# A change to a kernel

A Trainium2 kernel in raw Bass. Each change is traced through the code before it is run; then its result is given, and at the end why.

## The inputs

From the reference program:

~~~python
D_MODEL = 1024
BATCH = 1
SEQ = 512
DEPTH = 1
N_MEM = 256
XATTN_HEADS = 4
XATTN_HEAD_DIM = D_MODEL // XATTN_HEADS
D_FF = 2816
GLA_HEADS = 4
GLA_DK = 64
GLA_DV = 128
GLA_KEY_W = GLA_HEADS * GLA_DK
GLA_VAL_W = GLA_HEADS * GLA_DV
GATE_RANK = 16
GATE_TAU = 16.0
CHUNK = 64
CONV_W = 512
CONV_K = 3
D_MIX = GLA_VAL_W + CONV_W
EPS = 1e-6
IN_SPLITS = (GLA_KEY_W, GLA_KEY_W, GLA_VAL_W, GLA_VAL_W, GATE_RANK, GATE_RANK,
             CONV_W, CONV_W, CONV_W)
D_IN = sum(IN_SPLITS)
DEPTH_2 = 2
N_MIXERS = 2
N_META = 16
N_HEADS = 16
QK_NOPE_DIM = 64
QK_ROPE_DIM = 32
QK_HEAD_DIM = QK_NOPE_DIM + QK_ROPE_DIM
V_HEAD_DIM = 64
Q_LORA_RANK = 384
KV_LORA_RANK = 256
ROPE_THETA = 10000.0
Q_BLOCK = 128
POOL_WINDOWS = (2, 4, 8, 16)
N_POOL_GROUPS = len(POOL_WINDOWS)
POOL_GROUP_DIM = D_MODEL // N_POOL_GROUPS
CONV_WIDTH = 3
NORM_EPS = 1e-6
N_MLA_LAYERS = len(range(0, DEPTH_2, N_MIXERS))
N_POOL_LAYERS = DEPTH_2 - N_MLA_LAYERS
_drawn_inputs = setup_inputs
def setup_inputs(seed=0):
    out = dict(first_inputs(seed))
    for name, value in second_inputs(seed + 1).items():
        if name != "x":
            out[name + "_2"] = value
    return out
def setup_inputs(seed=0):
    import zlib
    import numpy as np
    out = dict(_drawn_inputs(seed))
    spreads = {}
    factors = {'ffn1_norm': 3.031,
     'gla_norm': 5.481,
     'conv_b': 3.444,
     'xattn_norm': 8.0,
     'mem_norm': 7.861,
     'ffn2_norm': 5.431,
     'ffn_conv_b_2': 5.291}
    for name, (base, spread) in spreads.items():
        noise = np.random.default_rng([zlib.crc32(name.encode()), seed]).standard_normal(out[name].shape)
        drawn = base * np.exp(spread * noise) if base else spread * noise
        out[name] = __import__('jax').numpy.asarray(drawn.astype(out[name].dtype))
    for name, factor in factors.items():
        out[name] = (out[name] * factor).astype(out[name].dtype)
    return out
~~~

## The kernel

This version passes the check below. Parts that the changes do not touch are left out, as marked.

~~~python
from contextlib import ExitStack
import numpy as np
import concourse.bass as bass
from concourse import mybir
F32 = mybir.dt.float32
F32R = mybir.dt.float32r
U32 = mybir.dt.uint32
ALU = mybir.AluOpType
ACT = mybir.ActivationFunctionType
AX = mybir.AxisListType
P = 128
D = 1024
KD = D // P
S1 = 512
META = 16
S2 = S1 + META
CW = S2 // 2
F = 2816
FT = F // P
PARTS = ((0, 8), (8, 8), (16, 6))
EPS = 1e-6
MEM = 256
# ... lines 23 to 25 left out
MH, NOPE, ROPE, VD = 16, 64, 32, 64
# ... lines 27 to 32 left out
C_ID, C_ONE, C_MF, C_MB, C_NEG, C_NEGM, C_DUP, C_ROPE, C_COR, C_RST = 0, 128, 256, 384, 512, 640, 656, 784, 1312, 1376
# ... lines 34 to 70 left out
class Signal:
    def __init__(self, sem):
        self.sem = sem
        self.order = {}
        self.done = 0
# ... lines 76 to 81 left out
    def inc(self, ins, key):
        self.done += 1
        assert self.order[key] == self.done, (key, self.done)
        ins.then_inc(self.sem, 1)
    def wait(self, eng, key):
        eng.wait_ge(self.sem, self.order[key])
# ... lines 88 to 99 left out
def program(nc, ctx, A, out):
    def sb(name, shape, dt=F32, scope=ctx):
        return scope.enter_context(nc.sbuf_tensor(name, shape, dt))
    def sem(name):
        return ctx.enter_context(nc.semaphore(name))
    X = sb("X", [P, KD, S2])
# ... lines 106 to 108 left out
    w_hi = sb("w_hi", [P, SPLIT, SLOT], F32R)
    w_lo = sb("w_lo", [P, SPLIT, SLOT], F32R)
    const = sb("const", [P, C_END])
    cols = sb("cols", [P, len(GROUP_ROWS), P])
    acc = sb("acc", [P, S2])
# ... lines 114 to 120 stand in the diff
    def column(name, index, tile, n=1):
        for g, group in enumerate(GROUP_ROWS):
            at = 0
            for nm, ix, rows in group:
                if nm == name and ix == index:
# ... lines 126 to 134 left out
    M = sb("M", [P, KD, S2], scope=ffn_scope)
# ... lines 136 to 177 left out
    m_ms = sb("m_ms", [P, MEM + 2], scope=xat)
    m_sd = sb("m_sd", [P, MEM + 2], scope=xat)
    m_rn = sb("m_rn", [P, MEM + 2], scope=xat)
    m_rt = sb("m_rt", [P, MEM + 2], scope=xat)
# ... lines 182 to 188 left out
    mla = ExitStack()
# ... lines 190 to 215 left out
    PS = [ctx.enter_context(nc.psum_tensor(f"PS{i}", [P, 2, 512], F32)) for i in range(4)]
# ... lines 217 to 220 left out
    unit_read = sem("unit_read")
    x_hi = sem("x_hi")
    x_lo = sem("x_lo")
    sq_done = sem("sq_done")
    acc_done = sem("acc_done")
    norm_sum = sem("norm_sum")
    norm_ms = sem("norm_ms")
    norm_sd = sem("norm_sd")
# ... lines 229 to 236 left out
    post_added = sem("post_added")
# ... lines 238 to 244 left out
    act_step = sem("act_step")
    pool_step = sem("pool_step")
    x_ready = Signal(sem("x_ready"))
# ... lines 248 to 250 left out
    act_mix = Signal(sem("act_mix"))
    dve_mix = Signal(sem("dve_mix"))
    pe_x = Signal(sem("pe_x"))
    act_x = Signal(sem("act_x"))
    dve_x = Signal(sem("dve_x"))
# ... lines 256 to 307 left out
    PHASE = {}
    def phase(name, segs):
        PHASE[name] = sum(4 * s.count if isinstance(s, Loop) else 1 for s in SEGS)
# ... lines 311 to 319 left out
    FLAT = []
# ... lines 321 to 326 left out
    NUNITS = len(FLAT)
# ... lines 328 to 383 left out
    def hi_to(act, n):
        while hi_next[0] <= min(n, NUNITS - 1):
            act_hi(act, hi_next[0], 0, FLAT[hi_next[0]])
            hi_next[0] += 1
    def psv(pair, blk):
        return PS[pair][:, 0, :] if blk == 1 else PS[pair][:, :, 0:CW]
# ... lines 390 to 395 left out
    def xt(m, blk):
        return X[:, m, META:S2] if blk == 1 else X[:, m, 0:S2]
    def hi(m, blk):
        return XHI[:, m, 0:width(blk)]
    def lo(m, blk):
        return XLO[:, m, 0:width(blk)]
    def pe_unit(pe, n, it, u, ahi, alo, outs, ready=None, cols0=0, signal=True, wait=True):
        if wait:
            if n >= 4 or not (isinstance(it, int) and it == 0):
                pe.wait_ge(unit_read, later(n, it, -3))
            pe.wait_ge(lo_done, later(n, it, 1))
        s = n % SPLIT
        for k in range(u.kt):
            if ready:
                ready(k)
            c0 = k * u.cols + cols0
            wh, wl = w_hi[:, s, c0:c0 + P], w_lo[:, s, c0:c0 + P]
            for ps, c, w in outs:
                nc.tensor.matmul(ps, wh, ahi(k)[:, c:c + w], start=(k == 0), stop=False)
            for ps, c, w in outs:
                nc.tensor.matmul(ps, wh, alo(k)[:, c:c + w], start=False, stop=False)
            for ps, c, w in outs:
                ins = nc.tensor.matmul(ps, wl, ahi(k)[:, c:c + w], start=False, stop=(k == u.kt - 1))
        if signal:
            ins.then_inc(unit_summed, 1)
    def outs_of(pair, blk):
        return [(PS[pair][:, c, 0:w], c0, w) for c, c0, w in chunks(blk)]
    def pe_norm(pe, s, pair, blk, source=acc, need=None):
        if need is None:
            pe.wait_ge(acc_done, KD * s + KD)
# ... lines 426 to 431 stand in the diff
            n[0] += 1
            ins.then_inc(sm, 1)
            eng.wait_ge(sm, n[0])
# ... lines 435 to 440 stand in the diff
    def act_loop(act, count, body):
        body(0)
        if count > 2:
            with act.Fori(1, count - 1) as it:
# ... lines 445 to 454 left out
    def first(it):
        return isinstance(it, int) and it == 0
    def act_split(act, d, m, j, blk, gain):
        nc.scalar.activation(hi(m, blk), xt(m, blk), ACT.Identity, scale=gain(m)).then_inc(x_hi, 1)
    def act_square(act, s, m, j, src, w):
        if not (static(m) and KD * s + m < 2):
            act.wait_ge(acc_done, m + (KD * s - 1))
        nc.scalar.activation(sq[:, j % 2, 0:w], src, ACT.Square).then_inc(sq_done, 1)
    def dve_split(dve, d, m, blk, gain):
        dve.wait_ge(x_hi, m + (KD * d + 1))
        nc.vector.scalar_tensor_tensor(lo(m, blk), xt(m, blk), gain(m), hi(m, blk).bitcast(F32), ALU.mult,
                                       ALU.subtract).then_inc(x_lo, 1)
    def dve_acc(dve, s, m, j, w):
        dve.wait_ge(sq_done, m + (KD * s + 1))
        if static(m) and m == 0:
            nc.vector.tensor_copy(acc[:, 0:w], sq[:, 0, 0:w]).then_inc(acc_done, 1)
        else:
            dve.wait_ge(acc_done, m + KD * s)
# ... lines 473 to 487 stand in the diff
        dve.wait_ge(norm_sd, s + 1)
        w += rc
        newton(link, rn[:, 0:w], ms[:, 0:w], rt[:, 0:w], sd[:, 0:w])
    def gain_of(name, index):
# ... lines 492 to 495 left out
    G_POST = [gain_of("norm_mix_post_2", i) for i in range(2)]
    G_FPRE = [gain_of("norm_ffn_pre_2", i) for i in range(2)]
    G_FPOST = [gain_of("norm_ffn_post_2", i) for i in range(2)]
    GROUP_SIZES = [sum(r for _, _, r in group) for group in GROUP_ROWS]
    def act_start(act):
# ... lines 501 to 511 left out
        for k in range(KD):
            x_ready.wait(act, ("x", k))
            act_split(act, D_FFN1, k, k, 1, G_FFN1)
            act_square(act, S_FFN1, k, k, xt(k, 1), S1)
    NDMA = sum(len(g) for g in GROUP_ROWS)
    def pe_start(pe):
# ... lines 518 to 528 left out
        for k in range(KD):
            pair = (k + 2) % 4
            if k == 2:
                pe.wait_ge(cols_ready, len(GROUP_ROWS))
            if k == 3:
                x_ready.wait(pe, "meta")
            if k >= 4:
                x_ready.wait(pe, ("x", k - 4))
            for t in range(S1 // P):
                ins = nc.tensor.transpose(PS[pair][:, 0, t * P:(t + 1) * P], x_in[:, t, k * P:(k + 1) * P], ident)
            turned.inc(ins, ("x", k))
        x_ready.wait(pe, ("x", KD - 1))
    def dve_start(dve):
# ... lines 542 to 545 left out
        turned.wait(dve, "meta")
        x_ready.inc(nc.vector.tensor_copy(X[:, :, 0:META], PS[1][:, 1, 0:KD * META].rearrange("p (k t) -> p k t", k=KD)),
                    "meta")
        for k in range(KD):
            turned.wait(dve, ("x", k))
            x_ready.inc(nc.vector.tensor_copy(xt(k, 1), PS[(k + 2) % 4][:, 0, :]), ("x", k))
            if k:
                dve_split(dve, D_FFN1, k - 1, 1, G_FFN1)
                dve_acc(dve, S_FFN1, k - 1, k - 1, S1)
        dve_split(dve, D_FFN1, KD - 1, 1, G_FFN1)
        dve_acc(dve, S_FFN1, KD - 1, KD - 1, S1)
    def pe_ffn(pe, name, blk, inv, s, d):
        n = PHASE[name]
        n0 = n
# ... lines 560 to 573 stand in the diff
            run_loop(pe, nt // 2, up)
            n += 2 * nt
            def down(it, n=n, f0=f0):
                for j in range(4):
                    ready = None
                    if first(it) and j == 0:
                        ready = lambda k: pe.wait_ge(hid_lo, inv * FT + f0 + k + 1)
                    pe_unit(pe, n + j, it, FLAT[n + j], lambda k: h_hi[:, k, 0:width(blk)],
                            lambda k: h_lo[:, k, 0:width(blk)], outs_of((n + j) % 4, blk), ready)
            run_loop(pe, 2, down)
            n += KD
    def act_ffn(act, name, blk, inv, s, after):
        n = PHASE[name]
        w = width(blk)
        cb = (inv - 2) * FT
        for pi, (f0, nt) in enumerate(PARTS):
            count = nt // 2
            def look(it, n, j, count):
                if static(it):
                    if n + j + 2 + 4 * it < NUNITS:
                        act_hi(act, n + j + 2, it, FLAT[n + j + 2 + 4 * it])
                else:
                    act_hi(act, n + j + 2, it, FLAT[n + (j + 2) % 4])
            def up(it, n=n, pi=pi, f0=f0, count=count):
                for a in range(2):
                    g = (inv * FT + f0 + a) + 2 * it
                    look(it, n, 2 * a, count)
                    if first(it) and pi == 0 and a == 0:
                        act_sqrt(act, s, w)
                    act.wait_ge(unit_read, later(n, it, 2 * a + 1))
                    if blk == 2:
                        f = (f0 + a) + 2 * it
                        nc.scalar.activation(g_conv[:, :], g_buf[:, 2:], ACT.Identity, scale=tap(inv - 2, 2, f),
# ... lines 607 to 612 left out
                    if blk == 2:
                        act.wait_ge(unit_read, later(n, it, 2 * a + 2))
                        nc.scalar.activation(u_conv[:, :], u_buf[:, 2:], ACT.Identity, scale=tap(inv - 2, 2, f + FT),
# ... lines 616 to 620 left out
            def down(it, n=n, pi=pi):
                for j in range(4):
                    look(it, n, j, 2)
                    if pi == len(PARTS) - 1:
# ... lines 625 to 633 left out
    def dve_ffn(dve, link, name, blk, inv, s, after):
# ... lines 635 to 641 left out
        r = sv(rn[:, 0:w], blk)
        n_down = None
        for pi, (f0, nt) in enumerate(PARTS):
            def up(it, n=n, f0=f0):
                for a in range(2):
                    g = (inv * FT + f0 + a) + 2 * it
                    f = (f0 + a) + 2 * it
                    for b, (buf, cv_) in enumerate(((g_buf, g_conv), (u_buf, u_conv))):
                        m = n + 2 * a + b
                        dst = buf[:, 2:2 + w] if blk == 2 else buf[:, 0:w]
                        dve.wait_ge(unit_summed, later(m, it, 1))
                        nc.vector.tensor_tensor(sv(dst, blk), psv(m % 4, blk), r, ALU.mult).then_inc(unit_read, 1)
                        if blk == 2:
# ... lines 655 to 657 left out
                            nc.vector.scalar_tensor_tensor(cv_[:, :], buf[:, 1:1 + w], tap(inv - 2, 1, ft), cv_[:, :],
                                                           ALU.mult, ALU.add).then_inc(conv_mid, 1)
                            dve.wait_ge(conv_mid, ci)
                            nc.vector.scalar_tensor_tensor(cv_[:, :], buf[:, 0:w], tap(inv - 2, 0, ft), cv_[:, :],
                                                           ALU.mult, ALU.add).then_inc(conv_done, 1)
# ... lines 663 to 674 left out
            def down(it, n=n, pi=pi, n_down=n_down):
                for j in range(4):
                    m = j + 4 * it
                    dve.wait_ge(unit_summed, later(n, it, j + 1))
                    ps = psv((n + j) % 4, blk)
                    if pi:
                        dve.wait_ge(unit_read, later(n_down, it, j + 1))
                    if blk == 1:
                        nc.vector.scalar_tensor_tensor(xt(m, 1), ps, 0.5, xt(m, 1), ALU.mult, ALU.add).then_inc(unit_read, 1)
                    elif pi == 0:
                        nc.vector.tensor_copy(sv(M[:, m, :], 2), ps).then_inc(unit_read, 1)
                    else:
                        nc.vector.tensor_tensor(sv(M[:, m, :], 2), ps, sv(M[:, m, :], 2), ALU.add).then_inc(unit_read, 1)
                    if pi == len(PARTS) - 1:
                        after(m, j)
            run_loop(dve, 2, down)
            n_down = n
            n += KD
# ... lines 693 to 714 stand in the diff
            act.wait_ge(post_added, KD * i + k + 1)
# ... lines 716 to 723 stand in the diff
                                          X[:, k, META + t * P:META + (t + 1) * P], ident)
            turned.inc(ins, ("out", t))
    def dve_out(dve):
        for t in range(S1 // P):
# ... lines 728 to 732 left out
    act_mix.declare("abs", "exp", "ln", "eq", "es", "ek", *[("r", j) for j in range(4)], *[("ktc", i) for i in range(4)],
                    *[("tap", j) for j in range(4)],
                    ("osq", 0), ("osq", 1), ("osd", 0), ("osq", 2), ("osd", 1), ("osq", 3), ("osd", 2), ("osd", 3))
# ... lines 736 to 747 left out
    def pe_mixer(pe):
        n = PHASE["mix"]
        H, L = (lambda k: hi(k, 1)), (lambda k: lo(k, 1))
        def unit(j, ready=None):
            pe_unit(pe, n + j, 0, FLAT[n + j], H, L, outs_of((n + j) % 4, 1), ready)
        unit(0, lambda k: pe.wait_ge(x_lo, KD * D_MIX + k + 1))
        pr_ = (n + 3) % 4
        pe.wait_ge(unit_read, n)
        pe_norm(pe, S_MIX, pr_, 1)
        for t in range(4):
            ins = nc.tensor.matmul(PS[pr_][:, 1, t:t + 1], acc[:, t * P:(t + 1) * P], ones[:, 0:1], start=True, stop=True)
        ins.then_inc(norm_sum, 1)
# ... lines 760 to 769 left out
        act_mix.wait(pe, "abs")
# ... lines 771 to 792 left out
        for j in range(4):
            for jj in range(2 if j < 4 else 0):
                unit(13 + 2 * j + jj)
            if j == 0:
                act_mix.wait(pe, ("ktc", 3))
# ... lines 798 to 836 left out
        def output_norm(h):
            act_mix.wait(pe, ("osq", h))
            dve_mix.wait(pe, ("att", 2 if h < 2 else 3))
            pe_mix.inc(nc.tensor.matmul(SIDE[h], ones, osq[h], start=True, stop=True), ("osum", h))
# ... lines 841 to 852 left out
        for j in range(KD):
# ... lines 854 to 856 left out
            pe_unit_order(pe, m, H, L, 1, lambda at: pe.wait_ge(x_lo, KD * D_MIXO + at + 1) if j == 0 else None)
    def pe_unit_order(pe, n, ahi, alo, blk, ready):
        u = FLAT[n]
# ... lines 860 to 862 left out
        for at, k in enumerate(MIXO_ORDER):
            ready(at)
            wh, wl = w_hi[:, s, k * P:(k + 1) * P], w_lo[:, s, k * P:(k + 1) * P]
            for ps, c, w in outs_of(n % 4, blk):
                nc.tensor.matmul(ps, wh, ahi(k)[:, c:c + w], start=(at == 0), stop=False)
                nc.tensor.matmul(ps, wh, alo(k)[:, c:c + w], start=False, stop=False)
                ins = nc.tensor.matmul(ps, wl, ahi(k)[:, c:c + w], start=False, stop=(at == u.kt - 1))
        ins.then_inc(unit_summed, 1)
    osq = [o_sq[:, h % 2, :] for h in range(4)]
    def act_mixer(act):
        n = PHASE["mix"]
        hi_to(act, n + 2)
        dve_mix.wait(act, "gz")
        act.dma_start(gate_w[0:16, 0:256], A["gate_fwd_w"][0]).then_inc(small_in, 16)
        act.dma_start(gate_w[16:32, 256:512], A["gate_bwd_w"][0]).then_inc(small_in, 16)
# ... lines 878 to 884 stand in the diff
            link(nc.scalar.activation(t1[:, i, :], SIDE[i], ACT.Abs, bias=gb[i]))
        dve_mix.wait(act, ("min", 3))
        act_mix.inc(nc.scalar.activation(t1[:, 3, :], SIDE[3], ACT.Abs, bias=gb[3]), "abs")
        act_mix.wait(act, "abs")
        act_mix.inc(nc.scalar.activation(t1[:, :, :], t1[:, :, :], ACT.Exp, scale=-1.0), "exp")
        act_mix.wait(act, "exp")
        act_mix.inc(nc.scalar.activation(t1[:, :, :], t1[:, :, :], ACT.Ln, bias=1.0), "ln")
        hi_to(act, n + 5)
        dve_mix.wait(act, "scan")
        act_mix.inc(nc.scalar.activation(t3[:, :, :], t1[:, :, :], ACT.Exp, scale=1.0 / 16), "eq")
        hi_to(act, n + 6)
        dve_mix.wait(act, "diff")
        link(nc.scalar.activation(dec[:, :, :], tot[:, :, :], ACT.Exp, scale=1.0 / 16))
        act_mix.inc(nc.scalar.activation(t2[:, :, :], t2[:, :, :], ACT.Exp, scale=1.0 / 16), "es")
        act_mix.wait(act, "eq")
        act_mix.inc(nc.scalar.activation(t1[:, :, :], t1[:, :, :], ACT.Exp, scale=-1.0 / 16), "ek")
        hi_to(act, n + 10)
        for j in range(4):
            hi_to(act, n + 9 + j + 2)
            act.wait_ge(unit_read, n + 9 + j + 1)
            act_mix.inc(nc.scalar.activation(r_act[:, j, :], mtmp[:, j % 2, :], ACT.Silu), ("r", j))
        for i in range(4):
            pe_mix.wait(act, ("kt", i))
            act_mix.inc(nc.scalar.activation(kst_tok[:, i, :, :], SIDE[i].rearrange("p (t f) -> p t f", t=4), ACT.Copy),
                        ("ktc", i))
        hi_to(act, n + 18)
        for j in range(4):
            hi_to(act, n + 17 + j + 2)
            dve_mix.wait(act, ("u", j))
            act_mix.inc(nc.scalar.activation(cv[:, j, :], cu[:, j, 1:S1 + 1], ACT.Identity,
                                             scale=column("conv_w", (0, 1), j), bias=column("conv_b", 0, j)), ("tap", j))
# ... lines 916 to 918 left out
        for j in range(4):
            dve_mix.wait(act, ("c", j))
            nc.scalar.activation(hi(4 + j, 1), cv[:, j, :], ACT.Copy).then_inc(x_hi, 1)
        def square(h):
            pe_mix.wait(act, ("o", h))
# ... lines 924 to 930 stand in the diff
        square(0)
        square(1)
        root(0)
        split(0)
# ... lines 935 to 942 left out
        act.wait_ge(x_lo, KD * (D_MIXO + 1))
# ... lines 944 to 950 left out
    def dve_out_units(dve, n, s):
        for m in range(KD):
            dve.wait_ge(unit_summed, n + m + 1)
            nc.vector.tensor_tensor(xt(m, 1), PS[(n + m) % 4][:, 0, :], xt(m, 1), ALU.add).then_inc(unit_read, 1)
            dve_acc(dve, s, m, m, S1)
    def act_split_all(act, d, gain, n):
        act.wait_ge(unit_summed, n)
        for m in range(KD):
            act_split(act, d, m, m, 1, gain)
    def dve_split_all(dve, d, gain):
        for m in range(KD):
            dve_split(dve, d, m, 1, gain)
    def dve_mixer(dve, link):
        n = PHASE["mix"]
        R = rn[:, 0:S1]
# ... lines 966 to 972 left out
        dve_norm(dve, link, S_MIX, (n + 3) % 4, 1, rc=4)
# ... lines 974 to 978 left out
        for i in range(4):
            dve_mix.inc(nc.vector.tensor_scalar(t2[:, i, :], SIDE[i], column("gate_fwd_b" if i < 2 else "gate_bwd_b", 0, i % 2),
                                                0.0, ALU.add, ALU.min), ("min", i))
        for t in range(2):
            nc.vector.tensor_tensor(ks[:, t, :], summed(3 + t), R, ALU.mult).then_inc(unit_read, 1)
        act_mix.wait(dve, "ln")
# ... lines 985 to 999 left out
        act_mix.wait(dve, "eq")
# ... lines 1001 to 1004 left out
        act_mix.wait(dve, "es")
# ... lines 1006 to 1009 left out
        act_mix.wait(dve, "ek")
# ... lines 1011 to 1014 left out
        for t in range(4):
            nc.vector.tensor_scalar(v_tok[:, t, :], SIDE[t], rn[:, S1 + t:S1 + t + 1], None, ALU.mult).then_inc(unit_read, 1)
        for j in range(4):
            if j >= 2:
                act_mix.wait(dve, ("r", j - 2))
# ... lines 1020 to 1043 left out
        act_mix.wait(dve, ("r", 3))
# ... lines 1045 to 1053 left out
        for j in range(4):
            act_mix.wait(dve, ("tap", j))
# ... lines 1056 to 1080 left out
        def lower(h):
            src = o_gla[:, h % 2, :] if h < 4 else cv[:, h - 4, :]
            dve.wait_ge(x_hi, KD * D_MIXO + MIXO_ORDER.index(h) + 1)
            nc.vector.tensor_tensor(lo(h, 1), src, hi(h, 1).bitcast(F32), ALU.subtract).then_inc(x_lo, 1)
        def normed(h):
            pe_mix.wait(dve, ("osum", h))
            dve_mix.inc(nc.vector.tensor_scalar(ms[:, 0:S1], SIDE[h], 1.0 / GDV, EPS, ALU.mult, ALU.add), ("oms", h))
            act_mix.wait(dve, ("osd", h))
            newton(link, rn[:, 0:S1], ms[:, 0:S1], rt[:, 0:S1], sd[:, 0:S1])
            if h >= 2:
                dve.wait_ge(x_lo, KD * D_MIXO + MIXO_ORDER.index(h - 2) + 1)
# ... lines 1092 to 1114 left out
    def pe_xat(pe):
# ... lines 1116 to 1119 left out
        for k in range(KD):
            if k >= 4:
                act_x.wait(pe, ("msq", k - 4))
                dve_x.wait(pe, ("mlo", k - 4))
# ... lines 1124 to 1126 left out
        for j in range(KD):
            pe_unit(pe, n + j, 0, FLAT[n + j], MHI, MLO, [(PS[(n + j) % 4][:, 0, 0:MEM], 0, MEM)],
                    (lambda k: dve_x.wait(pe, ("mlo", k))) if j == 0 else None)
            if j == 0:
                dve_x.wait(pe, ("macc", KD - 1))
# ... lines 1132 to 1136 left out
        dve_x.wait(pe, "mrn")
# ... lines 1138 to 1152 left out
        pe.wait_ge(acc_done, KD * (S_XAT + 1))
        pe_norm(pe, S_XAT, (n + 3) % 4, 1).then_inc(norm_sum, 1)
        for j in range(KD):
            if j == 3:
                pe.wait_ge(norm_ms, S_XAT + 1)
            pe_unit(pe, n + j, 0, FLAT[n + j], H, L, outs_of((n + j) % 4, 1),
                    (lambda k: pe.wait_ge(x_lo, KD * D_XAT + k + 1)) if j == 0 else None)
        n += KD
        pe.wait_ge(unit_read, n)
        def score(i):
            h, t = i // 4, i % 4
            if i >= 3:
                act_x.wait(pe, ("p", i - 3))
# ... lines 1166 to 1169 left out
        def turn(i):
            dve_x.wait(pe, ("pn", i))
            if i:
                act_x.wait(pe, ("tc", i - 1))
# ... lines 1174 to 1176 left out
        def values(h):
            act_x.wait(pe, ("tc", 4 * h + 3))
            if h >= 2:
                pe.wait_ge(x_lo, KD * D_XATO + 2 * (h - 2) + 2)
# ... lines 1181 to 1194 left out
        pe.wait_ge(x_lo, KD * (D_XATO + 1))
        for j in range(KD):
            pe_unit(pe, n + j, 0, FLAT[n + j], H, L, outs_of((n + j) % 4, 1))
    def act_xat(act):
        n = PHASE["xat"]
        for k in range(KD):
            pe_x.wait(act, ("mt", k))
            act_x.inc(nc.scalar.activation(m_hi[:, k, :], SIDE[k % 4][:, 0:MEM], ACT.Identity, scale=G_MEM(k)), ("mhi", k))
            if k >= 2:
                dve_x.wait(act, ("macc", k - 2))
            act_x.inc(nc.scalar.activation(m_sq[:, k % 2, :], SIDE[k % 4][:, 0:MEM], ACT.Square), ("msq", k))
# ... lines 1206 to 1212 stand in the diff
            hi_to(act, n + j + 2)
        n += 2 * KD
        act_sqrt(act, S_XAT, S1)
        for j in range(KD):
            hi_to(act, n + j + 2)
        n += KD
        def probs(i):
            dve_x.wait(act, ("max", i))
            if i >= 3:
                pe_x.wait(act, ("t", i - 3))
            act_x.inc(nc.scalar.activation(xp[:, i % 3, :], XS[i % 3], ACT.Exp, bias=xst[:, i, 0:1],
                                           accum_out=xst[:, i, 1:2]), ("p", i))
        def turned_copy(i):
# ... lines 1226 to 1229 left out
            act_x.inc(nc.scalar.activation(xpt[:, h % 2, :, t * P:(t + 1) * P], XT.rearrange("p (m q) -> p m q", m=2),
                                           ACT.Copy), ("tc", i))
        def upper(h):
            pe_x.wait(act, ("pv", h))
            for dt in range(2):
                nc.scalar.activation(hi(2 * h + dt, 1), PS[2 + h % 2][:, dt, :], ACT.Copy).then_inc(x_hi, 1)
# ... lines 1236 to 1246 left out
    def dve_xat(dve, link):
        n = PHASE["xat"]
        for k in range(KD):
            act_x.wait(dve, ("msq", k))
            dve_x.inc(nc.vector.scalar_tensor_tensor(m_lo[:, k, :], SIDE[k % 4][:, 0:MEM], G_MEM(k), m_hi[:, k, :].bitcast(F32),
                                                     ALU.mult, ALU.subtract), ("mlo", k))
            if k == 0:
                dve_x.inc(nc.vector.tensor_copy(m_acc[:, :], m_sq[:, 0, :]), ("macc", k))
            else:
                dve_x.wait(dve, ("macc", k - 1))
                dve_x.inc(nc.vector.tensor_tensor(m_acc[:, :], m_acc[:, :], m_sq[:, k % 2, :], ALU.add), ("macc", k))
# ... lines 1258 to 1267 stand in the diff
            dve.wait_ge(unit_summed, n + j + 1)
            nc.vector.tensor_tensor(xk[:, j, :], PS[(n + j) % 4][:, 0, 0:MEM], m_rn[:, 0:MEM], ALU.mult).then_inc(unit_read, 1)
        for hf in range(2):
            dve.wait_ge(unit_summed, n + KD + 4 * hf + 4)
            for t in range(2):
                for c in range(2):
                    nc.vector.tensor_scalar(xv[:, t, hf * 512 + c * 256:hf * 512 + (c + 1) * 256],
                                            SIDE[2 * hf + t][:, c * 256:(c + 1) * 256], m_rn[:, MEM + t:MEM + t + 1], None,
                                            ALU.mult).then_inc(unit_read, 1)
        n += 2 * KD
        dve_norm(dve, link, S_XAT, (n + 3) % 4, 1)
        for j in range(KD):
            dve.wait_ge(unit_summed, n + j + 1)
            nc.vector.scalar_tensor_tensor(xq[:, j, :], PS[(n + j) % 4][:, 0, :], float(XHD ** -0.5), rn[:, 0:S1], ALU.mult,
                                           ALU.mult).then_inc(unit_read, 1)
        n += KD
        def maximum(i):
            pe_x.wait(dve, ("s", i))
            dve_x.inc(nc.vector.tensor_reduce(xst[:, i, 0:1], XS[i % 3], AX.X, ALU.max, negate=True), ("max", i))
        def scaled(i):
            act_x.wait(dve, ("p", i))
            link(nc.vector.reciprocal(xst[:, i, 2:3], xst[:, i, 1:2]))
            dve_x.inc(nc.vector.tensor_scalar(xp[:, i % 3, :], xp[:, i % 3, :], xst[:, i, 2:3], None, ALU.mult), ("pn", i))
        def lower(h):
            for dt in range(2):
                dve.wait_ge(x_hi, KD * D_XATO + 2 * h + dt + 1)
                nc.vector.tensor_tensor(lo(2 * h + dt, 1), PS[2 + h % 2][:, dt, :], hi(2 * h + dt, 1).bitcast(F32),
                                        ALU.subtract).then_inc(x_lo, 1)
# ... lines 1296 to 1305 left out
    def pe_fin(pe):
        n = PHASE["ffn2"] + 68
        pe.wait_ge(unit_read, n)
        pe_norm(pe, S_FIN, n % 4, 1).then_inc(norm_sum, 1)
    def act_fin(act):
        act_sqrt(act, S_FIN, S1)
        for k in range(KD):
            x_ready.wait(act, ("fin", k))
            act_split(act, D_MLA, k, k, 2, G_PRE[0])
            act_square(act, S_MLA, k, k, X[:, k, :], S2)
    def dve_fin(dve, link):
        dve_norm(dve, link, S_FIN, (PHASE["ffn2"] + 68) % 4, 1)
        for k in range(KD + 1):
            if k < KD:
                x_ready.inc(nc.vector.scalar_tensor_tensor(xt(k, 1), xt(k, 1), G_FIN(k), rn[:, 0:S1], ALU.mult, ALU.mult),
# ... lines 1321 to 1327 stand in the diff
    TOK0 = {j: max(META + P * (j - 1), 0) for j in range(5)}
    OFF = {}
    for j in ITEMS:
        OFF[j] = sum(KEYS[i] for i in ITEMS[:ITEMS.index(j)])
    PLACE = {3: PS[1][:, 0, 0:400], 0: PS[1][:, 0, 400:416], 2: PS[1][:, 1, 0:272], 1: PS[1][:, 1, 272:416]}
# ... lines 1333 to 1340 left out
        for x, it in enumerate(items):
# ... lines 1342 to 1350 left out
        for x, it in enumerate(items):
# ... lines 1352 to 1360 left out
        for x, it in enumerate(items):
# ... lines 1362 to 1374 left out
        if t < 3:
            return cq_hi[:, t, :], cq_lo[:, t, :], column("mla_q_norm_2", 0, t), acc, t
        return ckv_hi[:, t - 3, :], ckv_lo[:, t - 3, :], column("mla_kv_norm_2", 0, t - 3), r_kv, t - 3
    def two(ap):
# ... lines 1379 to 1392 stand in the diff
        for pair, src in ((0, acc), (1, r_kv)):
            for ps, c, w in outs_of(pair, 2):
                nc.tensor.matmul(ps, ones, src[:, c:c + w], start=True, stop=True)
        for j in range(5):
            ins = nc.tensor.matmul(PS[2][:, 0, j:j + 1], r_kv[:, TOK0[j]:TOK0[j] + P], ones[:, 0:1], start=True, stop=True)
        pe_m.inc(ins, "sums")
        dve_m.wait(pe, "kr")
        for ps, c, w in outs_of(3, 2):
            ins = nc.tensor.matmul(ps, const[NOPE:, C_DUP:C_DUP + P], q4[NOPE:, 1, c:c + w], start=True, stop=True)
# ... lines 1402 to 1409 left out
        for j in range(KD):
            pe_unit(pe, n + j, 0, FLAT[n + j], lambda k: hi(k, 2), lambda k: lo(k, 2), outs_of((n + j) % 4, 2))
    def pe_pair(pe, p, n):
        last = 2 * p - 1
        if p:
            for j in ITEMS:
                act_m.wait(pe, ("p", last, j))
# ... lines 1417 to 1419 left out
        for k in range(2):
            for w, x, st, sp_ in ((wh, ckv_hi, k == 0, False), (wh, ckv_lo, False, False), (wl, ckv_hi, False, k == 1)):
                for ps, c, cw in outs_of(0, 2):
                    nc.tensor.matmul(ps, w[:, k, :], x[:, k, c:c + cw], start=st, stop=sp_)
        for j in range(5):
            dst = PS[1][:, 1, 0:P] if j == 0 else PS[1][:, 0, (j - 1) * P:j * P]
            for k in range(2):
                for w, x, st, sp_ in ((wh, ckv_hi, k == 0, False), (wl, ckv_hi, False, False), (wh, ckv_lo, False, k == 1)):
                    ins = nc.tensor.matmul(dst, x[:, k, TOK0[j]:TOK0[j] + P], w[:, 2 + k, :], start=st, stop=sp_)
        ins.then_inc(unit_summed, 1)
        n += 1
        if p:
            act_m.wait(pe, ("tc", last, ITEMS[-1]))
            dve_m.wait(pe, ("ol", last, 1))
        pe.wait_ge(lo_done, n + 1)
        s = n % SPLIT
        for a in range(2):
            for k in range(3):
                c0 = (2 * k + a) * P
                h, l = w_hi[:, s, c0:c0 + P], w_lo[:, s, c0:c0 + P]
                for w, x, st, sp_ in ((h, cq_hi, k == 0, False), (h, cq_lo, False, False), (l, cq_hi, False, k == 2)):
                    for ps, c, cw in outs_of(2 + a, 2):
                        ins = nc.tensor.matmul(ps, w, x[:, k, c:c + cw], start=st, stop=sp_)
# ... lines 1443 to 1446 left out
        def score(h, j):
# ... lines 1448 to 1452 left out
            if j == 4:
                for c in range(2):
                    nc.tensor.matmul(PS[0][:, c, 0:CW], q, k4[:, slot, c * CW:(c + 1) * CW], start=True, stop=(c == 0))
                dst, m0 = PS[0][:, 1, CW - P:CW], const[:, C_NEG:C_NEG + P]
            else:
                nc.tensor.matmul(PLACE[j], q, k4[:, slot, 0:KEYS[j]], start=True, stop=False)
                dst = PLACE[j] if j == 0 else PLACE[j][:, KEYS[j] - P:KEYS[j]]
# ... lines 1460 to 1471 left out
        def values(x):
# ... lines 1473 to 1476 left out
            dst = PS[3][p0:p0 + VD, 1, 0:P] if j == 4 else PS[3][p0:p0 + VD, 0, TOK0[j]:TOK0[j] + nq]
# ... lines 1478 to 1556 left out
    def dve_mla(dve, link):
# ... lines 1558 to 1603 left out
        for m in range(KD):
            dve.wait_ge(unit_summed, n + m + 1)
            nc.vector.tensor_copy(two(M[:, m, :]), psv((n + m) % 4, 2)).then_inc(unit_read, 1)
            dve_acc(dve, S_MLAP, m, m, S2)
    def dve_pair(dve, link, p, n):
# ... lines 1609 to 1621 left out
        def maximum(x):
            h, j = items[x]
            pe_m.wait(dve, ("s", h, group_of(j)[-1]))
            dve_m.inc(nc.vector.tensor_reduce(mst[:, h, j, 0:1], scores_of(j), AX.XY if j == 4 else AX.X, ALU.max, negate=True),
                      ("max", h, j))
        def scaled(x):
            h, j = items[x]
            act_m.wait(dve, ("p", h, j))
            link(nc.vector.reciprocal(mst[:, h, j, 2:3], mst[:, h, j, 1:2]))
# ... lines 1631 to 1650 left out
    def pool_out(eng, m):
        if m % 2:
            eng.wait_ge(unit_read, PHASE["pool"] + m // 2 + 1)
        else:
            pool_evac.wait(eng, m)
# ... lines 1656 to 1662 stand in the diff
            for k in range(2):
                pe.wait_ge(x_lo, KD * D_POOL + 2 * g + k + 1)
            for mt in range(2):
                m = 2 * g + mt
                if m >= 4:
                    pool_out(pe, m - 4)
                elif m == 0:
                    pe.wait_ge(norm_ms, S_POOL + 1)
                for k in range(2):
                    c0 = k * 256 + mt * P
                    wh, wl = w_hi[:, s, c0:c0 + P], w_lo[:, s, c0:c0 + P]
                    for w, x, st, sp_ in ((wh, hi, k == 0, False), (wh, lo, False, False), (wl, hi, False, k == 1)):
                        for ps, c, cw in outs_of(m % 4, 2):
                            ins = nc.tensor.matmul(ps, w, x(2 * g + k, 2)[:, c:c + cw], start=st, stop=sp_)
            ins.then_inc(unit_summed, 1)
    def act_pool(act):
        n = PHASE["pool"]
        for g in range(4):
            pool_mixed.wait(act, g)
            for k in range(2):
                nc.scalar.activation(hi(2 * g + k, 2), mixed[:, 2 * g + k, :], ACT.Copy).then_inc(x_hi, 1)
        for g in range(4):
            hi_to(act, n + g + 2)
            for mt in range(2):
                m = 2 * g + mt
                pool_out(act, m)
                act_square(act, S_POOLP, m, m, M[:, m, :], S2)
# ... lines 1690 to 1696 stand in the diff
            a = pa[:, 2 * g:2 * g + 2, :]
            src, span, turn = a, 1, 0
            while span < win:
                dst = (pb, pc)[turn]
                lo_ = 2 * span - 1
                link(nc.vector.tensor_tensor(dst[:, :, lo_:], src[:, :, lo_:], src[:, :, lo_ - span:S2 + 16 - span], ALU.add))
                src, span, turn = dst, 2 * span, 1 - turn
# ... lines 1704 to 1709 left out
            for k in (2 * g, 2 * g + 1):
                dve.wait_ge(x_hi, KD * D_POOL + k + 1)
                nc.vector.tensor_tensor(lo(k, 2), mixed[:, k, :], hi(k, 2).bitcast(F32), ALU.subtract).then_inc(x_lo, 1)
        for g in range(4):
            dve.wait_ge(unit_summed, n + g + 1)
            for mt in range(2):
                m = 2 * g + mt
                ins = nc.vector.tensor_scalar(two(M[:, m, :]), psv(m % 4, 2), column("pool_scale_2", 0, m), None, ALU.mult)
# ... lines 1718 to 1721 left out
            for mt in range(2):
                dve_acc(dve, S_POOLP, 2 * g + mt, mt, S2)
# ... lines 1724 to 1735 left out
    def _(pool):
        after = {PHASE[name] + 1: i for i, name in enumerate(("cffn0", "pool", "cffn1"))}
# ... lines 1738 to 1745 left out
    def _(act):
        act_start(act)
        act_ffn(act, "ffn1", 1, 0, S_FFN1, lambda m, j: (act_split(act, D_MIX, m, j, 1, G_MIX),
# ... lines 1749 to 1754 left out
        act_post(act, 0, S_MLAP, S_CF0, D_CF0, G_FPRE[0])
        act_ffn(act, "cffn0", 2, 2, S_CF0, lambda m, j: act_square(act, S_CF0P, m, j, M[:, m, :], S2))
        act_post(act, 1, S_CF0P, S_POOL)
        act_sqrt(act, S_POOL, S2)
        act_pool(act)
        act_post(act, 2, S_POOLP, S_CF1, D_CF1, G_FPRE[1])
        act_ffn(act, "cffn1", 2, 3, S_CF1, lambda m, j: act_square(act, S_CF1P, m, j, M[:, m, :], S2))
        act_post(act, 3, S_CF1P)
    @block.tensor
# ... lines 1764 to 1788 stand in the diff
        dve_start(dve)
        dve_ffn(dve, link, "ffn1", 1, 0, S_FFN1, lambda m, j: (dve_split(dve, D_MIX, m, 1, G_MIX),
                                                               dve_acc(dve, S_MIX, m, j, S1)))
        dve_mixer(dve, link)
        dve_xat(dve, link)
# ... lines 1794 to 1804 stand in the diff
INPUTS = ("x", "mem", "ffn1_norm", "ffn1_w_gate", "ffn1_w_up", "ffn1_w_down", "mix_norm", "w_in", "gate_fwd_w", "gate_fwd_b",
          "gate_bwd_w", "gate_bwd_b", "gla_norm", "conv_w", "conv_b", "w_out", "xattn_norm", "mem_norm", "xattn_w_q",
          "xattn_w_kv", "xattn_w_o", "ffn2_norm", "ffn2_w_gate", "ffn2_w_up", "ffn2_w_down", "final_norm", "meta_tokens_2",
          "norm_mix_pre_2", "norm_mix_post_2", "norm_ffn_pre_2", "norm_ffn_post_2", "mla_w_dqkv_2", "mla_q_norm_2", "mla_w_uq_2",
# ... lines 1809 to 1823 left out
~~~

## The check

Each version is built for the chip and then run in the instruction-level simulator with its race detector on. The run must end, and the outputs must be finite and agree with the reference within bounds. A version can fail by a data race, a semaphore race, a deadlock, NaN or inf, wrong values, a read of memory that it has not written, or a refusal by the build. The simulator fills memory that was never written with NaN and refuses most reads of bytes that still belong to an earlier tile.

## Change 1, to the kernel above

~~~diff
--- before.py
+++ after.py
@@ -114,7 +114,7 @@
     sq = sb("sq", [P, 2, S2])
     ms = sb("ms", [P, S2 + 8])
     rn = sb("rn", [P, S2 + 8])
-    post_t = sb("post_t", [P, 2, S2 + 8])
+    post_t = sb("post_t", [P, 3, S2 + 8])
     rt, sd = post_t[:, 0, :], post_t[:, 1, :]
     ident = const[:, C_ID:C_ID + P]
     ones = const[:, C_ONE:C_ONE + P]
@@ -426,6 +426,21 @@
         for ps, c, w in outs_of(pair, blk):
             ins = nc.tensor.matmul(ps, ones, source[:, c:c + w], start=True, stop=True)
         return ins
+    def pe_square(pe, s, pair, blk, k):
+        pe.wait_ge(sq_done, KD * s + k + 1)
+        for ps, c, w in outs_of(pair, blk):
+            ins = nc.tensor.matmul(ps, ones, sq[:, k % 2, c:c + w], start=(k == 0), stop=(k == KD - 1))
+        ins.then_inc(acc_done, 1)
+    def pe_first_unit(pe, n, s, d, blk, free):
+        pair = (n + 3) % 4
+        if free:
+            pe.wait_ge(unit_read, free)
+        def ready(k):
+            if k:
+                pe_square(pe, s, pair, blk, k - 1)
+            pe.wait_ge(x_lo, KD * d + k + 1)
+        pe_unit(pe, n, 0, FLAT[n], lambda k: hi(k, blk), lambda k: lo(k, blk), outs_of(n % 4, blk), ready)
+        pe_square(pe, s, pair, blk, KD - 1)
     def step_link(eng, sm):
         n = [0]
         def link(ins):
@@ -435,6 +450,7 @@
         return link
     block = ctx.enter_context(nc.Block())
     S_FFN1, S_MIX, S_XAT, S_FFN2, S_FIN, S_MLA, S_MLAP, S_CF0, S_CF0P, S_POOL, S_POOLP, S_CF1, S_CF1P = range(13)
+    PE_SUMMED = (S_MLA, S_CF0, S_POOL, S_CF1)
     D_FFN1, D_MIX, D_MIXO, D_XAT, D_XATO, D_FFN2, D_MLA, D_CF0, D_POOL, D_CF1 = range(10)
     turned.declare("cols", "meta", *[("x", k) for k in range(KD)], *[("out", t) for t in range(4)])
     x_ready.declare("meta", *[("x", k) for k in range(KD)], *[("fin", k) for k in range(KD)])
@@ -473,15 +489,25 @@
             nc.vector.tensor_tensor(acc[:, 0:w], acc[:, 0:w], sq[:, j % 2, 0:w], ALU.add).then_inc(acc_done, 1)
     def act_sqrt(act, s, w):
         act.wait_ge(norm_ms, s + 1)
-        nc.scalar.activation(sd[:, 0:w], ms[:, 0:w], ACT.Sqrt).then_inc(norm_sd, 1)
-    def newton(link, r, v, t, s):
-        link(nc.vector.reciprocal(r, s))
-        link(nc.vector.tensor_tensor(t, r, r, ALU.mult))
+        act_rsqrt(act, sd[:, 0:w], ms[:, 0:w]).then_inc(norm_sd, 1)
+    act_steps = [0]
+    def act_link(act, ins):
+        act_steps[0] += 1
+        ins.then_inc(act_step, 1)
+        act.wait_ge(act_step, act_steps[0])
+    def act_rsqrt(act, dst, v):
+        act_link(act, nc.scalar.activation(dst, v, ACT.Ln))
+        return nc.scalar.activation(dst, dst, ACT.Exp, scale=-0.5)
+    def newton(link, r, v, t, s, last=None):
+        link(nc.vector.tensor_tensor(t, s, s, ALU.mult))
         link(nc.vector.scalar_tensor_tensor(t, t, -0.5, v, ALU.mult, ALU.mult))
-        link(nc.vector.scalar_tensor_tensor(r, t, 1.5, r, ALU.add, ALU.mult))
+        (last or link)(nc.vector.scalar_tensor_tensor(r, t, 1.5, s, ALU.add, ALU.mult))
     def dve_norm(dve, link, s, pair, blk, rc=0):
         w = width(blk)
-        dve.wait_ge(norm_sum, s + 1)
+        if s in PE_SUMMED:
+            dve.wait_ge(acc_done, KD * (s + 1))
+        else:
+            dve.wait_ge(norm_sum, len([x for x in range(s + 1) if x not in PE_SUMMED]))
         if rc:
             link(nc.vector.tensor_scalar(ms[:, w:w + rc], PS[pair][:, 1, 0:rc], 1.0 / D, EPS, ALU.mult, ALU.add))
         nc.vector.tensor_scalar(sv(ms[:, 0:w], blk), psv(pair, blk), 1.0 / D, EPS, ALU.mult, ALU.add).then_inc(norm_ms, 1)
@@ -560,14 +586,18 @@
         for pi, (f0, nt) in enumerate(PARTS):
             def up(it, n=n, pi=pi):
                 for j in range(4):
+                    begin = first(it) and pi == 0
+                    if begin and j == 0 and s in PE_SUMMED:
+                        pe_first_unit(pe, n, s, d, blk, n)
+                        continue
                     ready = None
-                    if first(it) and pi == 0 and j == 0:
+                    if begin and j == 0:
                         ready = lambda k: pe.wait_ge(x_lo, KD * d + k + 1)
-                    if first(it) and pi == 0 and j == 3:
+                    if begin and j == 3:
                         pe.wait_ge(norm_ms, s + 1)
                     pe_unit(pe, n + j, it, FLAT[n + j], lambda k: hi(k, blk), lambda k: lo(k, blk),
                             outs_of((n + j) % 4, blk), ready)
-                    if first(it) and pi == 0 and j == 0:
+                    if begin and j == 0:
                         if n:
                             pe.wait_ge(unit_read, n)
                         pe_norm(pe, s, (n + 3) % 4, blk).then_inc(norm_sum, 1)
@@ -693,22 +723,20 @@
     def pe_post(pe, s, n):
         pe.wait_ge(unit_read, n)
         pe_norm(pe, s, n % 4, 2).then_inc(norm_sum, 1)
-    def dve_post(dve, link, i, s, n, gain, s_next=None, d_next=None, g_next=None):
+    def dve_post(dve, link, i, s, n, gain, d_next=None, g_next=None):
         dve_norm(dve, link, s, n % 4, 2)
-        for k in range(KD + 1):
+        for k in range(KD + 2):
             if k < KD:
-                if k >= 2:
-                    dve.wait_ge(post_added, KD * i + k - 1)
-                nc.vector.scalar_tensor_tensor(post_t[:, k % 2, 0:S2], M[:, k, :], gain(k), rn[:, 0:S2], ALU.mult,
+                if k >= 3:
+                    dve.wait_ge(post_added, KD * i + k - 2)
+                nc.vector.scalar_tensor_tensor(post_t[:, k % 3, 0:S2], M[:, k, :], gain(k), rn[:, 0:S2], ALU.mult,
                                                ALU.mult).then_inc(post_scaled, 1)
-            if k and s_next is not None:
-                if d_next is not None:
-                    dve_split(dve, d_next, k - 1, 2, g_next)
-                dve_acc(dve, s_next, k - 1, k - 1, S2)
+            if k >= 2 and d_next is not None:
+                dve_split(dve, d_next, k - 2, 2, g_next)
     def pool_post(pool, i):
         for k in range(KD):
             pool.wait_ge(post_scaled, KD * i + k + 1)
-            nc.gpsimd.tensor_tensor(X[:, k, :], X[:, k, :], post_t[:, k % 2, 0:S2], ALU.add).then_inc(post_added, 1)
+            nc.gpsimd.tensor_tensor(X[:, k, :], X[:, k, :], post_t[:, k % 3, 0:S2], ALU.add).then_inc(post_added, 1)
     def act_post(act, i, s, s_next=None, d_next=None, g_next=None):
         act_sqrt(act, s, S2)
         for k in range(KD if s_next is not None else 0):
@@ -716,8 +744,8 @@
             if d_next is not None:
                 act_split(act, d_next, k, k, 2, g_next)
             act_square(act, s_next, k, k, X[:, k, :], S2)
-    def pe_out(pe, need):
-        need(pe)
+    def pe_out(pe):
+        pe.wait_ge(post_added, 4 * KD)
         for t in range(S1 // P):
             for k in range(KD):
                 ins = nc.tensor.transpose(PS[t][:, k // 4, (k % 4) * P:(k % 4 + 1) * P],
@@ -878,7 +906,7 @@
         act_sqrt(act, S_MIX, S1 + 4)
         hi_to(act, n + 4)
         pe_mix.wait(act, "lg")
-        link = step_link(act, act_step)
+        link = lambda ins: act_link(act, ins)
         gb = [column("gate_fwd_b" if i < 2 else "gate_bwd_b", 0, i % 2) for i in range(4)]
         for i in range(3):
             dve_mix.wait(act, ("min", i))
@@ -924,7 +952,7 @@
             act_mix.inc(nc.scalar.activation(osq[h], PS[h][:, 0, :], ACT.Square), ("osq", h))
         def root(h):
             dve_mix.wait(act, ("oms", h))
-            act_mix.inc(nc.scalar.activation(sd[:, 0:S1], ms[:, 0:S1], ACT.Sqrt), ("osd", h))
+            act_mix.inc(act_rsqrt(act, sd[:, 0:S1], ms[:, 0:S1]), ("osd", h))
         def split(h):
             dve_mix.wait(act, ("y", h))
             nc.scalar.activation(hi(h, 1), o_gla[:, h % 2, :], ACT.Copy).then_inc(x_hi, 1)
@@ -1206,7 +1234,7 @@
         hi_to(act, n + 2)
         pe_x.wait(act, "msum")
         dve_x.wait(act, "mms")
-        act_x.inc(nc.scalar.activation(m_sd[:, :], m_ms[:, :], ACT.Sqrt), "msd")
+        act_x.inc(act_rsqrt(act, m_sd[:, :], m_ms[:, :]), "msd")
         hi_to(act, n + 3)
         act_split_all(act, D_XAT, G_XAT, n)
         for j in range(2, 2 * KD):
@@ -1258,10 +1286,7 @@
         pe_x.wait(dve, "msum")
         dve_x.inc(nc.vector.tensor_scalar(m_ms[:, :], SIDE[3][:, 0:MEM + 2], 1.0 / D, EPS, ALU.mult, ALU.add), "mms")
         act_x.wait(dve, "msd")
-        link(nc.vector.reciprocal(m_rn[:, :], m_sd[:, :]))
-        link(nc.vector.tensor_tensor(m_rt[:, :], m_rn[:, :], m_rn[:, :], ALU.mult))
-        link(nc.vector.scalar_tensor_tensor(m_rt[:, :], m_rt[:, :], -0.5, m_ms[:, :], ALU.mult, ALU.mult))
-        dve_x.inc(nc.vector.scalar_tensor_tensor(m_rn[:, :], m_rt[:, :], 1.5, m_rn[:, :], ALU.add, ALU.mult), "mrn")
+        newton(link, m_rn[:, :], m_ms[:, :], m_rt[:, :], m_sd[:, :], lambda ins: dve_x.inc(ins, "mrn"))
         dve_x.wait(dve, "mrn")
         dve_split_all(dve, D_XAT, G_XAT)
         for j in range(KD):
@@ -1321,7 +1346,6 @@
                             ("fin", k))
             if k:
                 dve_split(dve, D_MLA, k - 1, 2, G_PRE[0])
-                dve_acc(dve, S_MLA, k - 1, k - 1, S2)
     ITEMS = (4, 3, 0, 2, 1)
     KEYS = {j: META + P * j for j in range(5)}
     QROW = {j: max(META + P * (j - 1), 0) for j in range(5)}
@@ -1379,14 +1403,11 @@
         return ap.rearrange("p (c w) -> p c w", c=2)
     def pe_mla(pe):
         n = PHASE["mla"]
-        for j in range(6):
+        pe_first_unit(pe, n, S_MLA, D_MLA, 2, n)
+        for j in range(1, 6):
             if j == 3:
                 pe.wait_ge(norm_ms, S_MLA + 1)
-            pe_unit(pe, n + j, 0, FLAT[n + j], lambda k: hi(k, 2), lambda k: lo(k, 2), outs_of((n + j) % 4, 2),
-                    (lambda k: pe.wait_ge(x_lo, KD * D_MLA + k + 1)) if j == 0 else None)
-            if j == 0:
-                pe.wait_ge(unit_read, n)
-                pe_norm(pe, S_MLA, (n + 3) % 4, 2).then_inc(norm_sum, 1)
+            pe_unit(pe, n + j, 0, FLAT[n + j], lambda k: hi(k, 2), lambda k: lo(k, 2), outs_of((n + j) % 4, 2))
         n += 6
         pe.wait_ge(unit_read, n)
         dve_m.wait(pe, ("cacc", 4))
@@ -1656,7 +1677,8 @@
     def pe_pool(pe):
         n = PHASE["pool"]
         pe.wait_ge(unit_read, n)
-        pe_norm(pe, S_POOL, n % 4, 2).then_inc(norm_sum, 1)
+        for k in range(KD):
+            pe_square(pe, S_POOL, (n + 3) % 4, 2, k)
         for g in range(4):
             pe.wait_ge(lo_done, n + g + 1)
             s = (n + g) % SPLIT
@@ -1690,7 +1712,7 @@
     def dve_pool(dve, link):
         n = PHASE["pool"]
         link(nc.vector.memset(pa[:, :, 0:16], 0.0))
-        dve_norm(dve, link, S_POOL, n % 4, 2)
+        dve_norm(dve, link, S_POOL, (n + 3) % 4, 2)
         for g, win in enumerate(WINDOWS):
             for k in (2 * g, 2 * g + 1):
                 link(nc.vector.scalar_tensor_tensor(pa[:, k, 16:], X[:, k, :], G_PRE[1](k), rn[:, 0:S2], ALU.mult, ALU.mult))
@@ -1764,25 +1786,19 @@
     def _(pe):
         pe_start(pe)
         pe_ffn(pe, "ffn1", 1, 0, S_FFN1, D_FFN1)
-        done = lambda pe: pe.wait_ge(unit_read, NUNITS)
         pe_mixer(pe)
         pe_xat(pe)
         pe_ffn(pe, "ffn2", 1, 1, S_FFN2, D_FFN2)
         pe_fin(pe)
-        done = lambda pe: x_ready.wait(pe, ("fin", KD - 1))
         pe_mla(pe)
         pe_post(pe, S_MLAP, PHASE["mla"] + 30)
-        done = lambda pe: pe.wait_ge(post_added, KD)
         pe_ffn(pe, "cffn0", 2, 2, S_CF0, D_CF0)
         pe_post(pe, S_CF0P, PHASE["cffn0"] + 68)
-        done = lambda pe: pe.wait_ge(post_added, 2 * KD)
         pe_pool(pe)
         pe_post(pe, S_POOLP, PHASE["pool"] + 4)
-        done = lambda pe: pe.wait_ge(post_added, 3 * KD)
         pe_ffn(pe, "cffn1", 2, 3, S_CF1, D_CF1)
         pe_post(pe, S_CF1P, PHASE["cffn1"] + 68)
-        done = lambda pe: pe.wait_ge(post_added, 4 * KD)
-        pe_out(pe, done)
+        pe_out(pe)
     @block.vector
     def _(dve):
         link = step_link(dve, dve_step)
@@ -1794,11 +1810,11 @@
         dve_ffn(dve, link, "ffn2", 1, 1, S_FFN2, lambda m, j: dve_acc(dve, S_FIN, m, j, S1))
         dve_fin(dve, link)
         dve_mla(dve, link)
-        dve_post(dve, link, 0, S_MLAP, PHASE["mla"] + 30, G_POST[0], S_CF0, D_CF0, G_FPRE[0])
+        dve_post(dve, link, 0, S_MLAP, PHASE["mla"] + 30, G_POST[0], D_CF0, G_FPRE[0])
         dve_ffn(dve, link, "cffn0", 2, 2, S_CF0, lambda m, j: dve_acc(dve, S_CF0P, m, j, S2))
-        dve_post(dve, link, 1, S_CF0P, PHASE["cffn0"] + 68, G_FPOST[0], S_POOL)
+        dve_post(dve, link, 1, S_CF0P, PHASE["cffn0"] + 68, G_FPOST[0])
         dve_pool(dve, link)
-        dve_post(dve, link, 2, S_POOLP, PHASE["pool"] + 4, G_POST[1], S_CF1, D_CF1, G_FPRE[1])
+        dve_post(dve, link, 2, S_POOLP, PHASE["pool"] + 4, G_POST[1], D_CF1, G_FPRE[1])
         dve_ffn(dve, link, "cffn1", 2, 3, S_CF1, lambda m, j: dve_acc(dve, S_CF1P, m, j, S2))
         dve_post(dve, link, 3, S_CF1P, PHASE["cffn1"] + 68, G_FPOST[1])
         dve_out(dve)
~~~

### Trace

1. Hunks in order.
- `post_t` grows from 2 to 3 slots; `rt` and `sd` stay slots 0 and 1.
- New `pe_square` (PE sums `sq` into a PSUM pair, increments `acc_done`) and `pe_first_unit`.
- `PE_SUMMED = (S_MLA, S_CF0, S_POOL, S_CF1)`, i.e. 5, 7, 9, 11.
- `act_sqrt` becomes Ln, then Exp at -0.5. `act_link` counts `act_step`. `newton` takes `s` as an rsqrt. `dve_norm` waits on `acc_done` or a renumbered `norm_sum`.
- `pe_ffn` uses `pe_first_unit` for the PE-summed norms.
- `dve_post` and `pool_post` use three slots, the split lags by two and `dve_acc` is dropped. `pe_out` waits on `post_added`.
- The mixer `link`, `root`, `msd` and the memory norm use the new forms.
- `dve_fin` drops `dve_acc`. `pe_mla` and `pe_pool` use PE sums, and `dve_pool` reads pair `(n + 3) % 4`. The callers follow.

2. `post_t` costs 536 x 4 = 2144 more bytes per partition. Several allocations are left out, so the total cannot be formed.

3. Is `post_t` reused too early? Slot `k % 3` at k=3 waits for `KD * i + 1`, Pool's add 0 on slot 0. At k=7 it waits for `KD * i + 5`, the add of k=4 on slot 1. Across posts, i=1 k=2 writes slot 2, last read by Pool at i=0 k=5. Between them DVE passed `dve_norm` for S_CF0, which waits `acc_done` 64. That needs ACT's eight squares, each after its `post_added`. The same chain protects `sd` (slot 1) and `rt` (slot 0). Closed.

4. Is `acc_done`, now with two incrementing engines, ordered?
- S_FIN gives 33..40 from DVE. PE gives 41..48 for S_MLA, after `pe_fin` waited 40 inside `pe_norm`.
- DVE's S_MLAP `tensor_copy` at m=0 has no `acc_done` wait of its own, but `dve_norm(S_MLA)` already waited `KD * (s + 1)` = 48.
- S_CF0's 57..64 follow `pe_post`'s wait for 56; S_CF0P's follow DVE's wait for 64. S_POOL 73..80, S_POOLP, S_CF1 and S_CF1P alternate the same way.

The semaphore always changes hands through a wait for the full count.

5. Slots of `sq`: ACT at S_MLA m=0 waits 39, the DVE read of S_FIN m=6 in slot 0; m=1 waits 40. At m=2 it waits 41, the PE read of k=0. At m=7 it waits 46, the PE read of k=5 in slot 1. At S_MLAP m=0 it waits 47, the PE read of k=6. The increment sits on the last matmul of the square, and the Trainium skill's TensorE page has MATMULs completing in program order, so the earlier chunk is read too. Closed.

6. Does the post at i=0 deadlock? ACT does split k, then square k, and square m needs `pe_square(m-2)`.
- DVE k=0, 1, 2 scale freely; at k=2 `dve_split` 0 waits `x_hi`, given by ACT after `post_added` 1.
- PE passes `x_lo` 0 and runs k=0 of the unit. `ready(1)` then waits `sq_done` for square 0 and increments `acc_done` before it waits `x_lo` 1. That releases ACT's square 2.
- Middle trip: ACT square 4 needs `pe_square(2)`, in `ready(3)`, before `x_lo` of 3. PE gets there once `x_lo` of 2 is up, from DVE iteration 4, which needs `post_added` of add 1 and `x_hi` of 2.
- Last trip: DVE k=8 and k=9 only split 6 and 7, and PE's `pe_square` 7 follows the unit.

No edge points forward. `act_fin` with `dve_fin` has the same shape with `x_ready` in place of `post_added`.

7. PE now has to start unit n before ACT can finish its squares, so are the weights there? `pe_unit` waits `lo_done` for unit n. Before cffn1, `act_pool` runs `hi_to(n + g + 2)`, at g=3 up to cffn1's unit n+1. Before mla, `look` in ffn2 runs two units ahead. The Pool map is keyed `PHASE[name] + 1`, so unit n's low half precedes the post. For cffn0, ACT's calls in mla are left out; `look` there starts at n+2 and implies that n and n+1 came earlier, since `act_post` issues no `act_hi`. S_POOL squares need no unit. No cycle is shown.

8. PSUM pairs. Phase sizes are 68, 33, 32, 68, 30, 68, 4, so mla starts at 201, cffn0 at 231, pool at 299 and cffn1 at 303.
- mla: unit 201 in pair 1, squares in pair 0. Pair 1 held the S_FIN sum, read by DVE before any D_MLA `x_lo`, which `ready(0)` awaits.
- cffn0: unit in 3, squares in 2, freed by `unit_read` 231; the S_MLAP sum in 3 is read before `x_lo`.
- pool: squares in 302 % 4 = 2, and DVE reads 2. The m=0 unit waits `norm_ms` 10 before any pair is overwritten.
- cffn1: unit in 3, squares in 2. Pair 2's last reader, m=6, finished before the S_POOLP post could scale M.
- Unit n+3 reuses the squares' pair, and the `j == 3` wait on `norm_ms` is kept in `pe_ffn` and `pe_mla`.

9. Do interleaved groups clear each other's bits? By the Trainium skill's PSUM page a first matmul clears its bank on the written quadrants. Unit and squares use different pairs, and the two chunks of a pair use different banks. Start is at k=0 and stop at k=7. `sq[:, k % 2, c:c + w]` and `ones` are both fp32 in SBUF, legal PE operands. Closed.

10. `norm_sum`: S_FFN1..S_FIN keep 1..5. S_MLAP expects 6, S_CF0P 7, S_POOLP 8, S_CF1P 9. PE increments none for norms 5, 7, 9, 11: `pe_first_unit` ends without one and `continue` skips the old call. The counts agree.

11. Arithmetic: Exp(-0.5 Ln v) = v^-0.5, s = `sd`. `newton` gives t = s*s, t = -0.5*t*v, r = (t + 1.5)*s, the right step, so table error is roughly squared away. v includes EPS, so Ln is finite. The in-place Exp follows the Ln through `act_link`'s wait. `sd` is now read by the last op as well; at `root(h+1)` ACT first waits `("oms", h+1)`, issued after `newton`'s final link. In the memory norm `last` increments "mrn", which is awaited. Closed.

12. `act_step`: `act_steps` is one running count, shared by the mixer's `link` through the lambda. The calls lie in static code: in `act_ffn` under `first(it)`, elsewhere in Python loops. No dynamic loop repeats an increment.

13. Removed `dve_acc` in `dve_post`: what did its waits protect? `dve_pool` reads `X[:, k, :]` written by Pool; `dve_norm` waits `acc_done` 80, behind every `post_added`. The `pa` memset comes first, but DVE has passed the S_CF0P norm, after all cffn0 units. `dve_split` k-2 reads X after `x_hi`, itself after `post_added`. Closed.

14. `newton`'s meaning changed for every caller. The printed callers, `dve_norm`, `normed` and the memory norm, have matching producers. MLA's low-rank norms for `cq` and `ckv` are in left-out lines; whether they call `newton` over a Sqrt cannot be read.

15. Weighing: no printed line fails. The riskiest new access is PE reading `sq` while ACT refills it, with `acc_done` shared by two engines; `ins.then_inc(acc_done, 1)` with `act.wait_ge(acc_done, m + (KD * s - 1))` closes it. What remains is the unseen MLA norm and SBUF space. The forecast is a pass.

Verdict before the run: it passes the check (chance of passing: 77 in 100).

### Result

The version passed the check.

## Why change 1 passed

A near version deadlocked:

~~~text
DeadlockException: Deadlock detected!
simulate(): machine quiescent with 30 timeline(s) still parked — deadlock:
  core 0 I-1193: parked on SemWait { wait: SyncWait { sync_type: semaphore, id: 104, ant_name: Some("hi_done"), wait_mode: sem_ge_imm, wait_value: Some(3), wait_reg: None }, receive_overhead_ns: 35 }
  core 0 I-17772: parked on SemWait { wait: SyncWait { sync_type: semaphore, id: 108, ant_name: Some("x_hi"), wait_mode: sem_ge_imm, wait_value: Some(4), wait_reg: None }, receive_overhead_ns: 7 }
[cut]
~~~

From that version to this one:

~~~diff
--- before.py
+++ after.py
@@ -451,5 +451,5 @@
     block = ctx.enter_context(nc.Block())
     S_FFN1, S_MIX, S_XAT, S_FFN2, S_FIN, S_MLA, S_MLAP, S_CF0, S_CF0P, S_POOL, S_POOLP, S_CF1, S_CF1P = range(13)
-    PE_SUMMED = (S_FFN1, S_MLA, S_CF0, S_POOL, S_CF1)
+    PE_SUMMED = (S_MLA, S_CF0, S_POOL, S_CF1)
     D_FFN1, D_MIX, D_MIXO, D_XAT, D_XATO, D_FFN2, D_MLA, D_CF0, D_POOL, D_CF1 = range(10)
     turned.declare("cols", "meta", *[("x", k) for k in range(KD)], *[("out", t) for t in range(4)])
@@ -578,5 +578,7 @@
             if k:
                 dve_split(dve, D_FFN1, k - 1, 1, G_FFN1)
+                dve_acc(dve, S_FFN1, k - 1, k - 1, S1)
         dve_split(dve, D_FFN1, KD - 1, 1, G_FFN1)
+        dve_acc(dve, S_FFN1, KD - 1, KD - 1, S1)
     def pe_ffn(pe, name, blk, inv, s, d):
         n = PHASE[name]
@@ -597,5 +599,6 @@
                             outs_of((n + j) % 4, blk), ready)
                     if begin and j == 0:
-                        pe.wait_ge(unit_read, n)
+                        if n:
+                            pe.wait_ge(unit_read, n)
                         pe_norm(pe, s, (n + 3) % 4, blk).then_inc(norm_sum, 1)
             run_loop(pe, nt // 2, up)
~~~

The likeliest break is PE taking over the `acc_done` increments, because ACT's next square then depends on how far PE has come. At `act_square`, square m from m=2 on waits for the sum of square m-2.

For S_MLA, S_CF0 and S_CF1, PE is already inside the unit. `ready(k)` runs `pe_square(pe, s, pair, blk, k - 1)` before it waits `x_lo` for k, so every edge points backward. For S_POOL, `pe_pool` runs the eight `pe_square` calls in a loop of their own, with no `x_lo` wait between them.

S_FFN1 cannot work that way. `pe_start` ends with `x_ready.wait(pe, ("x", KD - 1))`, and only afterwards does `pe_ffn` begin. With S_FFN1 in the list and `dve_acc` gone from `dve_start`, ACT issues splits 0, 1 and 2, so `x_hi` is 3, and then stops at square 2, which needs `acc_done` 1. DVE copies X for k=4 and then parks in `dve_split` of 3, waiting `x_hi` 4. That is the printed wait. PE never gets `("x", 7)`. The `hi_done` 3 wait is likely Pool, starved by the stopped ACT.

Here `PE_SUMMED = (S_MLA, S_CF0, S_POOL, S_CF1)` leaves S_FFN1 out, and `dve_acc(dve, S_FFN1, k - 1, k - 1, S1)` supplies `acc_done` from DVE inside the start loop. The deciding rule, a cycle of semaphore waits, comes from the code; the message confirms one edge.

On a chip. No chip run of this version is shown, and a pass in the simulator leaves that open.

The trace in hindsight. The forecast was right. Step 6 decided it: it ran the ACT, PE and DVE chain and found that `pe_square` for k-1 precedes the `x_lo` wait for k. Steps 4, 5 and 10 support it; their counts (41..48 and 57..64 on `acc_done`, 39, 41 and 46 on the square waits, 6 to 9 on `norm_sum`) recount correctly. The trace never walked `dve_start` against `pe_start`, where the near version fails; this version keeps the DVE sum there. Steps 2, 7 and 14 rested partly on left-out lines. The result settles SBUF space and the weight look-ahead at cffn0.

To carry over. When an accumulation that frees a buffer moves to another engine, check for each use that this engine can reach its first increment without a result that waits behind the freed buffer; a start-up phase with its own full wait may need the old path.
